# A change to a kernel

A Trainium2 kernel in raw Bass. Each change is traced through the code before it is run; then its result is given, and at the end why.

## The inputs

From the reference program:

~~~python
D_MODEL = 1024
BATCH = 1
SEQ = 1024
DEPTH = 2
GRID_W = 64
CTX_LEN = 256
N_GROUPS = 4
GROUP_W = D_MODEL // N_GROUPS
MIX_W = N_GROUPS * GROUP_W
N_H = 4
HEAD_DIM = GROUP_W // N_H
ROT_DIM = HEAD_DIM // 2
ROPE_THETA = 10000.0
Q_BLOCK = 128
DIFF_QK = HEAD_DIM // 2
MLA_Q_RANK = D_MODEL // 4
MLA_KV_RANK = D_MODEL // 8
MLA_NOPE = HEAD_DIM
MLA_ROPE = ROT_DIM
GLA_DK = HEAD_DIM // 2
GLA_GATE_RANK = 16
GLA_GATE_NORM = 16.0
RET_DK = HEAD_DIM // 2
CHUNK = 64
FFN_HIDDEN = -(-8 * D_MODEL // (3 * 256)) * 256
RMS_EPS = 1e-6
IN_SIZES = (
    N_H * 2 * DIFF_QK, N_H * 2 * DIFF_QK, N_H * HEAD_DIM,
    MLA_Q_RANK, MLA_KV_RANK, MLA_ROPE,
    N_H * GLA_DK, N_H * GLA_DK, N_H * HEAD_DIM, N_H * HEAD_DIM,
    GLA_GATE_RANK, GLA_GATE_RANK,
    N_H * RET_DK, N_H * RET_DK, N_H * HEAD_DIM, N_H * HEAD_DIM,
)
IN_WIDTH = sum(IN_SIZES)
IN_SPLITS = tuple(int(s) for s in np.cumsum(IN_SIZES)[:-1])
kernel_name = 'hybrid_parallel_group_dit_trunk'
def setup_inputs(seed: int = 0) -> dict:
    key = jax.random.key(seed)
    ks = jax.random.split(key, 22)
    def nrm(k, shape, s):
        return jax.random.normal(k, shape, jnp.float32) * s
    eps = 2.0 ** (-5.0 - np.arange(N_H))
    ret_logit = jnp.asarray(np.log((1.0 - eps) / eps).astype(np.float32))
    return {
        'x': nrm(ks[0], (BATCH, SEQ, D_MODEL), 1.0),
        'c': nrm(ks[1], (BATCH, D_MODEL), 1.0),
        'ctx': nrm(ks[2], (BATCH, CTX_LEN, D_MODEL), 1.0),
        'c_ctx': nrm(ks[3], (D_MODEL,), 1.0),
        'ada_w': nrm(ks[4], (DEPTH, D_MODEL, 6 * D_MODEL), 0.5 * D_MODEL ** -0.5),
        'ada_b': nrm(ks[5], (DEPTH, 6 * D_MODEL), 0.02),
        'norm_g': 1.0 + nrm(ks[6], (DEPTH, 4, D_MODEL), 0.02),
        'w_in': nrm(ks[7], (DEPTH, D_MODEL, IN_WIDTH), D_MODEL ** -0.5),
        'diff_lam': nrm(ks[8], (DEPTH, 4, DIFF_QK), 0.1),
        'diff_norm': 1.0 + nrm(ks[9], (DEPTH, HEAD_DIM), 0.02),
        'mla_q_norm': 1.0 + nrm(ks[10], (DEPTH, MLA_Q_RANK), 0.02),
        'mla_kv_norm': 1.0 + nrm(ks[11], (DEPTH, MLA_KV_RANK), 0.02),
        'mla_w_uq': nrm(ks[12], (DEPTH, MLA_Q_RANK, N_H * (MLA_NOPE + MLA_ROPE)), MLA_Q_RANK ** -0.5),
        'mla_w_ukv': nrm(ks[13], (DEPTH, MLA_KV_RANK, N_H * (MLA_NOPE + HEAD_DIM)), MLA_KV_RANK ** -0.5),
        'gla_w_gate': nrm(ks[14], (DEPTH, 2, GLA_GATE_RANK, N_H * GLA_DK), GLA_GATE_RANK ** -0.5),
        'gla_b_gate': nrm(ks[15], (DEPTH, 2, N_H * GLA_DK), 0.1),
        'gla_norm': 1.0 + nrm(ks[16], (DEPTH, HEAD_DIM), 0.02),
        'ret_decay': ret_logit + nrm(ks[17], (DEPTH, 2, N_H), 0.01),
        'ret_norm': 1.0 + nrm(ks[18], (DEPTH, HEAD_DIM), 0.02),
        'w_out': nrm(ks[19], (DEPTH, MIX_W, D_MODEL), MIX_W ** -0.5),
        'ffn_w_in': nrm(ks[20], (DEPTH, D_MODEL, 2 * FFN_HIDDEN), D_MODEL ** -0.5),
        'ffn_w_out': nrm(ks[21], (DEPTH, FFN_HIDDEN, D_MODEL), FFN_HIDDEN ** -0.5),
    }
def setup_inputs(seed=0):
    import zlib
    import numpy as np
    out = dict(_drawn_inputs(seed))
    spreads = {}
    factors = {'diff_lam': 5.914,
     'diff_norm': 8.0,
     'mla_q_norm': 8.0,
     'mla_kv_norm': 8.0,
     'gla_b_gate': 5.286,
     'gla_norm': 8.0,
     'ret_norm': 8.0}
    for name, (base, spread) in spreads.items():
        noise = np.random.default_rng([zlib.crc32(name.encode()), seed]).standard_normal(out[name].shape)
        drawn = base * np.exp(spread * noise) if base else spread * noise
        out[name] = jnp.asarray(drawn.astype(out[name].dtype))
    for name, factor in factors.items():
        out[name] = (out[name] * factor).astype(out[name].dtype)
    return out
~~~

## The kernel

This version passes the check below. Parts that the changes do not touch are left out, as marked.

~~~python
from contextlib import ExitStack
import concourse.bass as bass
from concourse import mybir
F32 = mybir.dt.float32
ALU = mybir.AluOpType
ACT = mybir.ActivationFunctionType
AX = mybir.AxisListType
P = 128
BANK = 512
D = 1024
KD = D // P
CTX, LAT = 256, 1024
N = CTX + LAT
NT = N // P
CT = CTX // P
DEPTH = 2
NH = 4
HD = 64
DK = 32
QR, KVR = 256, 128
MQ = HD + DK
GR = 16
CH = 64
NC = N // CH
# ... lines 25 to 34 left out
for _name, _size in SIZES:
    COL[_name] = IN_W
    IN_W += _size
# ... lines 38 to 45 stand in the diff
R_QKD = R_A
R_GR = R_QKD + 4 * N
R_QM = R_GR + 4 * N
R_KM = R_QM + 4 * N
R_VM = R_KM + 4 * N
# ... lines 51 to 57 stand in the diff
def build(nc, t):
    ctx = ExitStack()
    with ctx:
        def sb(name, shape):
            return ctx.enter_context(nc.sbuf_tensor(name, shape, F32))
        made = {}
        def sem(name):
            if name not in made:
                made[name] = ctx.enter_context(nc.semaphore(name))
            return made[name]
# ... lines 68 to 71 left out
        arena = sb("arena", [P, ARENA])
        def region(start, *dims, parts=P):
            size = 1
            for d in dims:
                size *= d
            assert start + size <= ARENA
            a = arena[0:parts, start:start + size]
            if len(dims) == 2:
                a = a.rearrange("p (a b) -> p a b", a=dims[0])
            if len(dims) == 3:
                a = a.rearrange("p (a b c) -> p a b c", a=dims[0], b=dims[1])
            if len(dims) == 4:
                a = a.rearrange("p (a b c d) -> p a b c d", a=dims[0], b=dims[1], c=dims[2])
            return a
        psum = ctx.enter_context(nc.psum_tensor("psum", [P, 8 * BANK], F32))
        def bank(b, n=BANK, parts=P):
            return psum[0:parts, b * BANK:b * BANK + n]
        ident = sb("ident", [P, P])
# ... lines 90 to 97 left out
        sil = sb("sil", [P, KD * 2])
# ... lines 99 to 124 left out
        def handover(who, eng):
            turn[who] += 1
            eng.drain().then_inc(sem("stage_done"), 1)
# ... lines 128 to 151 left out
        N_SQ, N_TMP, N_RS = R_A, R_A + 2 * N, R_A + 4 * N
# ... lines 153 to 158 left out
        def take(*dims, parts=P):
            size = 1
            for d in dims:
                size *= d
            _at[0] += size
            return region(_at[0] - size, *dims, parts=parts)
# ... lines 165 to 167 left out
        T_QN, T_QNT, T_GT = take(3, P), take(3, P), take(P, parts=2 * GR)
# ... lines 169 to 182 left out
        EST = [[take(3, CH) for p in range(2)] for d in range(2)]
        QBD = [[take(NH, CH) for p in range(2)] for d in range(2)]
        SCM = [take(NH, CH, parts=CH) for d in range(2)]
        UM = [take(NH, HD) for d in range(2)]
        STATE = [take(NH * HD) for d in range(2)]
        KDT = [take(P, parts=CH) for d in range(2)]
        _at[0] = R_H
        A_QD, A_QM = take(2, P), take(NH, P, parts=MQ)
        A_P = [take(N) for _ in range(2)]
        A_PT = [take(NT, P) for _ in range(2)]
        A_OUT = take(512)
        A_CM, A_NM, A_L, A_RL = take(3), take(MAPS), take(MAPS), take(MAPS)
# ... lines 195 to 199 left out
        _at[0] = R_A
        F_HM = [take(D) for _ in range(2)]
        F_SB = [take(512) for _ in range(2)]
# ... lines 203 to 215 stand in the diff
                        scm_ready1=1, pt_dve=1, att_kept=2, fin_kept_v0=1, fin_kept_v1=1, y_kept_v0=1, y_kept_v1=1,
                        up_done=2, fin_ready=1),
            "sp": dict(att_out=16),
# ... lines 219 to 224 left out
        def _(sp):
            free("sp", sp)
            for dst, name in ((ident, "c_ident"), (rope, "c_rope"), (heads, "c_heads"), (causal, "c_causal"),
                              (rel, "c_rel"), (steps, "c_steps"), (sil_in, "cond")):
                sp.dma_start(dst[:], t[name]).then_inc(sem("const_in"), 16)
# ... lines 230 to 237 stand in the diff
                                 (qnorm[:], t["q_norm"][l]), (kvnorm[:], t["kv_norm"][l]),
                                 (dec_in[:, 8:10], t["decay_col"][l]), (lam_v[:], t["lam"][l].partition_broadcast(P)),
                                 (dec_in[:, 0:8], t["decay"][l].partition_broadcast(P))):
# ... lines 241 to 244 left out
            def norm(i):
# ... lines 246 to 250 left out
                if n["y"] is not None:
                    last = n["pre"] is None
                    for k in range(KD):
                        sp.wait_ge(sem("x_new"), (i - 1) * KD + k + 1)
                        xk = region(X_AT, KD, N)[:, k, c0:N]
                        dst = t["out"][:, k, :] if last else xdram[:, k, c0:N]
# ... lines 257 to 259 left out
            def project(l):
                small(l)
                with sp.Fori(0, IN_CHUNKS // 2) as u:
                    for s in range(2):
                        sp.wait_ge(sem("in_made1"), l * 40 + u * 10 + 5 * (s + 1))
# ... lines 265 to 278 left out
            def scan(l, g):
                inst = 2 * l + g
                col = COL["rv" if g else "gv"]
                for a, b in SCANS:
                    with sp.Fori(0, (b - a) // 2) as pair:
                        i = a + 2 * pair
                        for p in range(2):
                            for d in range(2):
                                sp.wait_ge(sem(f"o_made{d}"), inst * NC + i + p + 1)
                                sp.dma_start(region(R_V + (2 * d + p) * 256, 256, parts=CH),
# ... lines 289 to 294 left out
                sp.wait_ge(sem("o_out"), 32 * (inst + 1))
                handover("sp", sp)
# ... lines 297 to 307 stand in the diff
                    sp.wait_ge(sem("att_out"), 16 * (base + count) + 16)
                handover("sp", sp)
            def finish(l):
                c0, count, base = fin_loop(l)
# ... lines 312 to 318 stand in the diff
                        for dst, src in ((F_HM[s][:, 0:512], rows(att)), (F_HM[s][:, 512:1024], rows(scans[0])),
                                         (F_SB[s], rows(scans[1])),
                                         (F_G[s][:, 0:256], rows(proj)[:, COL["gr"]:COL["gr"] + 256]),
                                         (F_G[s][:, 256:512], rows(proj)[:, COL["rg"]:COL["rg"] + 256])):
                            sp.dma_start(dst, src).then_inc(sem(f"fin_in{s}"), 16)
                handover("sp", sp)
            def columns(l, j):
                kk, w_at = (KD, R_A) if j == 0 else (KH, R_B)
# ... lines 327 to 332 left out
            def hidden(l):
                with sp.Fori(0, KH // 2) as u:
                    for s in range(2):
                        sp.wait_ge(sem(f"up_made{s}"), l * (KH // 2) + u + 1)
                        sp.dma_start(region(R_B + s * KD * 2 * P, KD * 2 * P), t["ffn_in"][l, 2 * u + s]
# ... lines 338 to 341 left out
            for l in range(DEPTH):
# ... lines 343 to 355 left out
        def _(pe):
            mm = nc.tensor.matmul
# ... lines 358 to 375 stand in the diff
                c0 = n["c0"]
                for pas in range((n["y"] is not None) + (n["pre"] is not None)):
                    if pas:
                        pe.wait_ge(sem("rstd_ready"), rs_count[i] + pas)
                    for k in range(KD):
                        at = sq_count[i] + pas * KD + k
                        pe.wait_ge(sem("sq_ready"), at + 1)
                        for c, w in spans(c0):
                            last = mm(psum[:, c - c0:c - c0 + w], ones[:], region(N_SQ, 2, N)[:, k % 2, c:c + w],
                                      start=(k == 0), stop=(k == KD - 1))
                        last.then_inc(sem("sq_read"), 1)
                handover("pe", pe)
            def project(l):
                h = region(R_H, KD, N)
                with pe.Fori(0, IN_CHUNKS // 2) as u:
                    for s in range(2):
                        w = region(R_A + s * KD * IN_C, KD, IN_C)
                        pe.wait_ge(sem(f"win_in{s}"), 16 * (l * (IN_CHUNKS // 2) + u + 1))
                        for tt in range(NT):
                            n, par = 5 * s + tt // 2, tt % 2
                            pe.wait_ge(sem(f"in_kept{par}"), l * 40 + u * 10 + n + 1)
                            for k in range(KD):
                                last = mm(bank(2 * par + n % 2, IN_C), h[:, k, tt * P:(tt + 1) * P], w[:, k, :],
                                          start=(k == 0), stop=(k == KD - 1))
                            last.then_inc(sem(f"in_made{par}"), 1)
                handover("pe", pe)
            def prepare(l):
                pe.wait_ge(sem("small_in"), 160 * (l + 1))
                with pe.Fori(0, NT // 2) as u:
                    for s in range(2):
# ... lines 406 to 409 left out
                        pe.wait_ge(sem("qn_ready"), T + 3)
                        pe.wait_ge(sem("kept0"), T + 1)
                        pe.wait_ge(sem("kept12"), T + 1)
# ... lines 413 to 421 left out
                        nc.tensor.transpose(bank(2)[0:2 * GR, 3 * P:4 * P], tile[:, COL["gf"]:COL["gf"] + 2 * GR], ident[:]
                                            ).then_inc(sem("turned1"), 1)
                        pe.wait_ge(sem("kept12"), T + 2)
                        pe.wait_ge(sem("mq_ready"), T + 1)
                        pe.wait_ge(sem("mk_ready"), T + 1)
# ... lines 427 to 429 left out
                        for d in range(2):
                            last = mm(bank(5)[:, d * P:(d + 1) * P], wgate[:, d, :], T_GT, start=True, stop=True)
                        last.then_inc(sem("made2"), 1)
                        pe.wait_ge(sem("mq_ready"), T + 2)
                        pe.wait_ge(sem("mk_ready"), T + 2)
                        pe.wait_ge(sem("kept6"), T + 1)
                        pe.wait_ge(sem("kept7"), T + 1)
                        for b, src in ((6, T_MQ), (7, T_MK)):
                            for h in range(NH):
                                last = nc.tensor.transpose(bank(b)[0:MQ, h * P:(h + 1) * P], src[:, h, :], ident[:])
                        last.then_inc(sem("turned3"), 1)
                handover("pe", pe)
            def scan(l, g):
                inst = 2 * l + g
                for a, b in SCANS:
                    with pe.Fori(0, (b - a) // 2) as pair:
                        i = a + 2 * pair
                        for p in range(2):
# ... lines 448 to 467 left out
                            for d in range(2):
                                for h in range(NH):
                                    last = mm(bank(4 + d, NH * HD, CH)[:, h * HD:(h + 1) * HD], SCM[d][:, h, :],
                                              V[d][p][:, h * HD:(h + 1) * HD], start=False, stop=(h == NH - 1),
                                              skip_group_check=True)
                                last.then_inc(sem(f"o_made{d}"), 1)
                handover("pe", pe)
            def attend(l):
                for first, count, base, segs, nk in att_loops(l):
                    pieces = spans(0) if nk == NT else [(0, CTX)]
                    with pe.Fori(0, count) as i:
                        M0 = (base + i) * MAPS
                        def scores(m):
# ... lines 481 to 486 left out
                            else:
                                q, k = A_QM[:, m - 8, :], region(R_KM, 4, N, parts=MQ)[:, m - 8, :]
                            for c, w in pieces:
                                mm(psum[:, c:c + w], q, k[:, c:c + w], start=True, stop=True,
                                   ).then_inc(sem("scored"), 1)
                        def turn_probs(m):
# ... lines 493 to 500 stand in the diff
                                                           A_P[m % 2][:, kt * P:(kt + 1) * P], ident[:])
                            last.then_inc(sem("turned"), 1)
                        def values(m):
# ... lines 504 to 508 left out
                            for kt in range(nk):
                                last = mm(bank(6 + m % 2, HD), A_PT[m % 2][:, kt, :], v[:, kt, h * HD:(h + 1) * HD],
                                          start=(kt == 0), stop=(kt == nk - 1))
                            last.then_inc(sem("pv_made"), 1)
                        for m in range(MAPS + 2):
                            if m < MAPS:
                                scores(m)
                            if 1 <= m <= MAPS:
# ... lines 517 to 540 stand in the diff
                src = region(src_at, kk, N)
                c0 = first_token(l, True)
                with pe.Fori(0, KD // 2) as u:
                    for s in range(2):
# ... lines 545 to 549 left out
                        for a, n in spans(c0):
                            for k in range(kk):
                                last = mm(psum[:, 3 * s * BANK + a - c0:3 * s * BANK + a - c0 + n], w[:, k, :],
                                          src[:, k, a:a + n], start=(k == 0), stop=(k == kk - 1))
                        last.then_inc(sem(f"y_made{s}"), 1)
                handover("pe", pe)
            def hidden(l):
                h = region(R_H, KD, N)
                c0 = first_token(l, True)
                with pe.Fori(0, KH // 2) as u:
                    for s in range(2):
# ... lines 561 to 563 left out
                        for half in range(2):
                            pe.wait_ge(sem("up_done" if half else "silu_done"), n + (2 if half else 1))
                            for a, c in spans(c0):
                                for k in range(KD):
                                    last = mm(psum[:, 3 * half * BANK + a - c0:3 * half * BANK + a - c0 + c],
                                              w[:, k, half, :], h[:, k, a:a + c], start=(k == 0), stop=(k == KD - 1))
                            last.then_inc(sem(f"up_made{s}" if half else "gate_made"), 1)
# ... lines 571 to 573 left out
            for l in range(DEPTH):
# ... lines 575 to 587 left out
        def _(act):
            activation = nc.scalar.activation
            free("act", act)
            act.wait_ge(sem("const_in"), 16 * 9)
# ... lines 592 to 597 stand in the diff
                c0 = n["c0"]
                at, rs = sq_count[i], rs_count[i]
                for pas, (src_at, last) in enumerate(([(n["y"], False)] if n["y"] is not None else []) +
# ... lines 601 to 613 left out
                    activation(r[:, c0:N], psum[:, 0:N - c0], ACT.Ln, scale=1.0 / D, bias=eps[:, 0:1])
                    act.drain()
# ... lines 616 to 625 left out
            def project(l):
                with act.Fori(0, IN_CHUNKS // 2) as u:
                    for s in range(2):
                        act.wait_ge(sem(f"proj_out{s}"), 16 * (l * 4 + u + 1))
                        for j in range(5):
                            n = 5 * s + j
                            act.wait_ge(sem("in_made0"), l * 40 + u * 10 + n + 1)
                            nc.scalar.copy(region(R_A + 2 * KD * IN_C + s * NT * IN_C, NT, IN_C)[:, 2 * j, :],
                                           bank(n % 2, IN_C)).then_inc(sem("in_kept0"), 1)
# ... lines 635 to 642 left out
            def prepare(l):
# ... lines 644 to 646 left out
                act.drain()
                activation(dec_t[:], dec_t[:], ACT.Ln, bias=1.0)
                activation(lam_e[:], lam_s[:], ACT.Exp).then_inc(sem("dec_ln"), 1)
                with act.Fori(0, NT // 2) as u:
                    for s in range(2):
# ... lines 652 to 657 left out
                        act.wait_ge(sem("turned1"), T + 2)
                        activation(qn[:, 0:QR], mq, ACT.Square, accum_out=T_SS[:, 0:1])
                        activation(qn[:, QR:QR + KVR], mkv, ACT.Square, accum_out=T_SS[:, 1:2])
                        act.drain()
                        activation(T_RS[:, 0:1], T_SS[:, 0:1], ACT.Ln, scale=1.0 / QR, bias=eps[:, 0:1])
                        activation(T_RS[:, 1:2], T_SS[:, 1:2], ACT.Ln, scale=1.0 / KVR, bias=eps[:, 0:1])
                        act.drain()
                        activation(T_RS[:], T_RS[:], ACT.Exp, scale=-0.5)
                        act.drain()
                        nc.scalar.mul(qn[:, 0:QR], mq, T_RS[:, 0:1])
                        nc.scalar.mul(qn[:, QR:QR + KVR], mkv, T_RS[:, 1:2]).then_inc(sem("qn_ready"), 1)
                        act.wait_ge(sem("turned1"), T + 3)
                        nc.scalar.copy(region(R_GR, 4, NT, P)[:, :, tok, :], bank(1).rearrange("p (j c) -> p j c", j=4))
                        act.wait_ge(sem("made2"), T + 1)
# ... lines 672 to 674 left out
                        nc.scalar.copy(T_GT, bank(2)[0:2 * GR, 3 * P:4 * P]).then_inc(sem("kept12"), 1)
                        act.wait_ge(sem("made2"), T + 2)
                        act.wait_ge(sem("turned3"), T + 1)
# ... lines 678 to 680 left out
                        for d in range(2):
                            last = activation(region(R_GZ, 2, NT, P)[:, d, tok, :], bank(5)[:, d * P:(d + 1) * P],
                                              ACT.Identity, bias=bgate[:, d:d + 1])
                        last.then_inc(sem("mk_ready"), 1)
                        act.wait_ge(sem("turned3"), T + 2)
                        nc.scalar.copy(region(R_KM, 4, NT, P, parts=MQ)[:, :, tok, :],
                                       bank(7, parts=MQ).rearrange("p (j c) -> p j c", j=4)).then_inc(sem("kept7"), 1)
                handover("act", act)
            def scan_factors(l, g):
                if g == 0:
# ... lines 691 to 693 left out
                    act.drain()
# ... lines 695 to 708 left out
                else:
                    act.wait_ge(sem("log_dec_ready"), l + 1)
                    for d in range(2):
# ... lines 712 to 716 left out
                        last = activation(dec_v[:, d, :], log_dec[:, 8 + d:9 + d].to_broadcast([P, NC]), ACT.Exp,
                                          scale=float(CH))
                    last.then_inc(sem("ret_factors"), 1)
                handover("act", act)
            def scan(l, g):
                inst = 2 * l + g
                for a, b in SCANS:
                    with act.Fori(0, (b - a) // 2) as pair:
                        i = a + 2 * pair
                        for p in range(2):
                            n = inst * NC + i + p
                            for d in range(2):
                                act.wait_ge(sem(f"kd_turned{d}"), n + 1)
                                act.wait_ge(sem(f"u_made{d}"), n + 1)
                                nc.scalar.copy(KDT[d], bank(2 + d, P, CH)).then_inc(sem(f"kd_kept{d}"), 1)
# ... lines 732 to 736 left out
            def attend(l):
                for first, count, base, segs, nk in att_loops(l):
                    keys = nk * P
                    with act.Fori(0, count) as i:
                        M0 = (base + i) * MAPS
                        for m in range(MAPS + 1):
                            if m < MAPS:
                                act.wait_ge(sem("max_ready"), M0 + m + 1)
                                act.wait_ge(sem("turned"), M0 + m + 1)
                                activation(A_P[m % 2][:, 0:keys], psum[:, 0:keys], ACT.Exp, bias=A_NM[:, m:m + 1],
                                           accum_out=A_L[:, m:m + 1]).then_inc(sem("exp_done"), 1)
                            if m >= 1:
                                act.wait_ge(sem("turned"), M0 + m - 1 + 3)
                                act.wait_ge(sem("pv_made"), M0 + m - 1 + 1)
                                w = 4 if nk == NT else 1
                                nc.scalar.copy(A_PT[(m - 1) % 2][:, 0:w, :].rearrange("p a b -> p (a b)"),
                                               bank(3, w * P)).then_inc(sem("pt_act"), 1)
                handover("act", act)
            def finish(l):
                c0, count, base = fin_loop(l)
                with act.Fori(0, count // 2) as u:
                    for s in range(2):
# ... lines 759 to 762 left out
                        activation(F_SQ, F_HM[s], ACT.Square).then_inc(sem("fin_sq"), 1)
                        activation(F_SG, F_G[s], ACT.Silu)
                        act.wait_ge(sem("fin_ss"), T + 1)
# ... lines 766 to 771 stand in the diff
                handover("act", act)
            def columns(l, j):
                c0 = first_token(l, True)
                dst = region(Y1 if j == 0 else R_H, KD, N)
                with act.Fori(0, KD // 2) as u:
                    for s in range(2):
                        act.wait_ge(sem(f"y_made{s}"), (2 * l + j) * (KD // 2) + u + 2)
                        for q, (a, n) in enumerate(spans(c0)):
                            if q != 1:
                                last = nc.scalar.copy(dst[:, 2 * u + s, a:a + n],
                                                      psum[:, 3 * s * BANK + a - c0:3 * s * BANK + a - c0 + n])
                        last.then_inc(sem(f"y_kept_a{s}"), 1)
# ... lines 784 to 810 left out
        def _(dve):
# ... lines 812 to 816 left out
            def keep_modulation(src, first, n_m):
                return v.tensor_tensor(mods_f[:, bass.ds(first, n_m), :], src.rearrange("p (m s) -> p m s", s=2),
                                       ada_b[:, bass.ds(first, n_m)].unsqueeze(2).to_broadcast([P, n_m, 2]), ALU.add)
            def with_gain(l, row, gain):
                for st in range(2):
                    m = mods_v[:, l, row, :, st]
                    if row % 3 == 1:
                        v.scalar_tensor_tensor(out=m, in0=m, scalar=1.0, in1=gains_v[:, l, gain, :], op0=ALU.add, op1=ALU.mult)
# ... lines 825 to 832 stand in the diff
            def norm(i):
                n = NORMS[i]
                c0 = n["c0"]
                x, h = region(X_AT, KD, N), region(R_H, KD, N)
                if n["y"] is not None:
                    y, r = region(n["y"], KD, N), region(N_RS, N)
                    dve.wait_ge(sem("rstd_ready"), rs_count[i] + 1)
                    for k in range(KD):
# ... lines 841 to 843 left out
                        dve.drain()
                        for st, a, b in streams(c0):
                            last = v.scalar_tensor_tensor(out=x[:, k, a:b], in0=tmp[:, a:b],
                                                          scalar=mods_v[:, n["layer"], n["gate"], k, st:st + 1],
                                                          in1=x[:, k, a:b], op0=ALU.mult, op1=ALU.add)
                        last.then_inc(sem("x_new"), 1)
# ... lines 850 to 857 left out
            def project(l):
                v.memset(wgate, 0.0).then_inc(sem("wgate_zero"), 1)
                with dve.Fori(0, IN_CHUNKS // 2) as u:
                    for s in range(2):
                        dve.wait_ge(sem(f"proj_out{s}"), 16 * (l * 4 + u + 1))
                        for j in range(5):
                            n = 5 * s + j
                            dve.wait_ge(sem("in_made1"), l * 40 + u * 10 + n + 11)
# ... lines 866 to 868 left out
            def rotate(out, x, scratch, tok, nh):
# ... lines 870 to 874 left out
                dve.drain()
                v.tensor_tensor(out[:, :, 0:half], xc[:, :, 0:half], xs[:, :, half:DK], ALU.subtract)
                return v.tensor_tensor(out[:, :, half:DK], xc[:, :, half:DK], xs[:, :, 0:half], ALU.add)
            def prepare(l):
# ... lines 879 to 882 left out
                dve.drain()
# ... lines 884 to 890 left out
                with dve.Fori(0, NT // 2) as u:
                    for s in range(2):
# ... lines 893 to 898 left out
                        dve.wait_ge(sem("turned1"), T + 2)
# ... lines 900 to 902 left out
                        dve.wait_ge(sem("turned1"), T + 3)
# ... lines 904 to 907 left out
                        dve.wait_ge(sem("turned3"), T + 1)
                        v.tensor_copy(T_MK[:, :, HD:MQ], T_RM.to_broadcast([P, NH, DK]))
                        dve.wait_ge(sem("made2"), T + 2)
# ... lines 911 to 913 left out
                        dve.wait_ge(sem("turned3"), T + 2)
# ... lines 915 to 918 left out
            def scan_factors(l, g):
# ... lines 920 to 922 left out
                if g == 0:
# ... lines 924 to 928 left out
                    dve.drain()
# ... lines 930 to 933 left out
                    dve.drain()
                    v.tensor_scalar(z, a, 1.0 / GATE_NORM, None, ALU.mult)
                    dve.drain()
                    x1, x2, x3 = (x.rearrange("p (c i) -> p c i", c=NC) for x in (T1, T2, T3))
                    for d in range(2):
# ... lines 939 to 942 left out
                        dve.drain()
                        if d == 0:
                            e, mid = x1, x1[:, :, CH // 2 - 1:CH // 2]
                        else:
                            v.tensor_tensor(la, T1, la, ALU.subtract)
                            dve.drain()
# ... lines 949 to 952 left out
                        dve.drain()
# ... lines 954 to 969 left out
            def scan(l, g):
# ... lines 971 to 974 left out
                for a, b in SCANS:
                    with dve.Fori(0, (b - a) // 2) as pair:
                        i = a + 2 * pair
                        for p in range(2):
# ... lines 979 to 985 left out
                            for d in range(2):
# ... lines 987 to 989 left out
                                dve.drain()
# ... lines 991 to 994 left out
            def attend(l):
                for first, count, base, segs, nk in att_loops(l):
                    pieces = spans(0) if nk == NT else [(0, CTX)]
                    with dve.Fori(0, count) as i:
                        M0 = (base + i) * MAPS
                        for m in range(MAPS + 2):
                            if m < MAPS:
# ... lines 1002 to 1004 left out
                                dve.drain()
                                v.tensor_reduce(A_NM[:, m:m + 1], A_CM[:, 0:len(pieces)], AX.X, ALU.max, negate=True
                                                ).then_inc(sem("max_ready"), 1)
                            if 1 <= m <= MAPS:
# ... lines 1009 to 1011 left out
                                v.tensor_copy(A_PT[(m - 1) % 2][:, w0:w1, :].rearrange("p a b -> p (a b)"),
                                              psum[:, 4 * BANK:4 * BANK + (w1 - w0) * P]).then_inc(sem("pt_dve"), 1)
                            if m >= 2:
# ... lines 1015 to 1019 left out
                                dve.drain()
                                if o < 8 and o % 2:
                                    v.tensor_tensor(rl, rl, neg_lam[:], ALU.mult)
                                    dve.drain()
# ... lines 1024 to 1027 left out
                                if o < 8 and o % 2:
                                    last = v.scalar_tensor_tensor(out=dst, in0=src, scalar=rl, in1=dst, op0=ALU.mult,
                                                                  op1=ALU.add)
# ... lines 1031 to 1046 stand in the diff
                dve.wait_ge(sem("outg_in"), 16 * (l + 1))
                v.tensor_scalar(F_OUTG[:, 0:256], F_OUTG[:, 0:256], 1.0 - lambda_init(l), None, ALU.mult)
                dve.drain()
                with dve.Fori(0, count // 2) as u:
                    for s in range(2):
# ... lines 1052 to 1063 left out
                        dve.drain()
                        v.tensor_tensor(hm[:, 0:256], hm[:, 0:256], F_OUTG[:, 0:256], ALU.mult)
                        v.tensor_tensor(hm[:, 512:1024], hm[:, 512:1024], F_OUTG[:, 512:1024], ALU.mult)
                        dve.drain()
                        v.tensor_tensor(hm[:, 512:1024], hm[:, 512:1024], F_SG, ALU.mult).then_inc(sem("fin_ready"), 1)
# ... lines 1069 to 1074 stand in the diff
                dst = region(Y1 if j == 0 else R_H, KD, N)
                a, n = spans(c0)[1]
                with dve.Fori(0, KD // 2) as u:
                    for s in range(2):
                        dve.wait_ge(sem(f"y_made{s}"), (2 * l + j) * (KD // 2) + u + 2)
                        v.tensor_copy(dst[:, 2 * u + s, a:a + n],
                                      psum[:, 3 * s * BANK + a - c0:3 * s * BANK + a - c0 + n]).then_inc(sem(f"y_kept_v{s}"), 1)
                handover("dve", dve)
            def hidden(l):
                c0 = first_token(l, True)
                with dve.Fori(0, KH // 2) as u:
                    for s in range(2):
# ... lines 1087 to 1089 left out
                        v.tensor_tensor(region(R_A, KH, N)[:, 2 * u + s, c0:N], region(R_B + 4 * KD * P + s * N, N)[:, c0:N],
                                        psum[:, 3 * BANK:3 * BANK + N - c0], ALU.mult).then_inc(sem("up_done"), 1)
# ... lines 1092 to 1108 left out
        def _(pool):
# ... lines 1110 to 1146 left out
def constants():
# ... lines 1148 to 1150 left out
    row, col = (tok // 64).astype(np.float32), (tok % 64).astype(np.float32)
# ... lines 1152 to 1164 left out
    c["c_causal"] = np.ascontiguousarray(np.broadcast_to(seen[:, :, None, :], (CH, 2, NH, CH))).reshape(CH, -1)
    c["c_rel"] = np.maximum(dist, 0).astype(np.float32).reshape(CH, -1)
    at = np.arange(CH, dtype=np.float32)
    edges = np.stack([at + 1, CH - 1 - at, CH - at, at])
    c["c_steps"] = np.ascontiguousarray(np.broadcast_to(edges.reshape(1, -1), (P, 4 * CH)))
    return c
def laid_out(i):
    import numpy as np
    a = {k: np.asarray(v) for k, v in i.items()}
    def on_parts(w, lead):
        s = w.shape
        w = w.reshape(s[:lead] + (s[lead] // P, P) + s[lead + 1:])
        return np.moveaxis(w, lead + 1, lead)
    def chunked(w, n_chunks):
        w = on_parts(w, 1)
        w = w.reshape(w.shape[:3] + (n_chunks, -1)).transpose(0, 3, 1, 2, 4)
        return np.ascontiguousarray(w).reshape(DEPTH, n_chunks, P, -1)
    r = constants()
    r["x"] = np.ascontiguousarray(on_parts(np.concatenate([a["ctx"][0], a["x"][0]], 0).T, 0))
# ... lines 1184 to 1194 stand in the diff
    g = on_parts(a["ffn_w_in"], 1).reshape(DEPTH, P, KD, 2, KH, P).transpose(0, 4, 1, 2, 3, 5)
    r["ffn_in"] = np.ascontiguousarray(g).reshape(DEPTH, KH, P, -1)
    r["w_uq"] = np.ascontiguousarray(on_parts(a["mla_w_uq"], 1))
    r["w_ukv"] = a["mla_w_ukv"]
    r["w_gate"] = np.ascontiguousarray(a["gla_w_gate"].transpose(0, 2, 1, 3))
    r["b_gate"] = np.ascontiguousarray(a["gla_b_gate"].transpose(0, 2, 1))
    r["q_norm"] = np.ascontiguousarray(a["mla_q_norm"].reshape(DEPTH, 2, P).transpose(0, 2, 1))
    r["kv_norm"] = a["mla_kv_norm"].reshape(DEPTH, P, 1)
    r["decay"] = a["ret_decay"].reshape(DEPTH, 8)
    r["decay_col"] = np.ascontiguousarray(np.repeat(a["ret_decay"].transpose(0, 2, 1), DK, 1))
    r["lam"] = a["diff_lam"].reshape(DEPTH, 4 * DK)
    one = np.ones((DEPTH, 256), np.float32)
# ... lines 1207 to 1221 left out
~~~

## The check

Each version is built for the chip and then run in the instruction-level simulator with its race detector on. The run must end, and the outputs must be finite and agree with the reference within bounds. A version can fail by a data race, a semaphore race, a deadlock, NaN or inf, wrong values, a read of memory that it has not written, or a refusal by the build. The simulator fills memory that was never written with NaN and refuses most reads of bytes that still belong to an earlier tile.

## Change 1, to the kernel above

~~~diff
--- before.py
+++ after.py
@@ -38,8 +38,8 @@
 IN_CHUNKS = 8
 IN_C = IN_W // IN_CHUNKS
 ADA_FIRST = 2 * KD
-ADA_M0 = 4
-ADA_M = 5
+ADA_M = BANK // P
+ADA_T = 2
 MAPS = 3 * NH
 R_H = 0
 R_A = KD * N
@@ -51,7 +51,7 @@
 R_VD = R_VM + NT * 256
 R_GZ = R_VD + NT * 256
 R_B = R_GZ + 2 * N
-ARENA = R_B + 2 * ADA_M * D
+ARENA = R_B + 9800
 def lambda_init(layer):
     import math
     return 0.8 - 0.6 * math.exp(-0.3 * layer)
@@ -203,13 +203,16 @@
         F_G = [take(512) for _ in range(2)]
         F_SQ, F_SG, F_OUTG = take(D), take(512), take(D)
         F_SS, F_RS = take(16), take(16)
+        ADA_ROWS0 = region(R_B, ADA_FIRST * P, parts=2)
+        F_ADA = [take(ADA_T, KD, BANK) for _ in range(2)]
+        F_ROWS = take(ADA_T * BANK, parts=2)
         def fin_loop(l):
             return (0, NT, 0) if l == 0 else (CT, NT - CT, NT // 2)
         FREE = {
-            "pe": dict(ada_made=1, in_made1=10, turned1=2, made2=1, turned3=1, o_made0=2, o_made1=2,
+            "pe": dict(rows_made=2, rows_turned=1, in_made1=10, turned1=2, made2=1, turned3=1, o_made0=2, o_made1=2,
                        u_made0=1, u_made1=1, scored=1, turned=2, pv_made=2, fin_turned0=1, fin_turned1=1, y_made0=1,
                        y_made1=1, up_made0=1, up_made1=1),
-            "act": dict(in_kept0=2, qn_ready=2, kept12=1, mk_ready=1, kept7=1, kd_kept0=1, kd_kept1=1, o_kept0=1,
+            "act": dict(rows_kept=1, in_kept0=2, qn_ready=2, kept12=1, mk_ready=1, kept7=1, kd_kept0=1, kd_kept1=1, o_kept0=1,
                         o_kept1=1, exp_done=1, pt_act=1, fin_kept_a0=1, fin_kept_a1=1, y_kept_a0=1, y_kept_a1=1,
                         silu_done=1, proj_out0=16, proj_out1=16),
             "dve": dict(ada_kept=1, in_kept1=2, roped=2, kept0=1, mq_ready=1, kept6=1, scm_ready0=1,
@@ -230,8 +233,8 @@
             for dst, name in ((gains, "norm_g"), (ada_b, "ada_b")):
                 sp.dma_start(dst[:], t[name]).then_inc(sem("const_in"), 16)
             def first_modulation():
-                for c in range(ADA_FIRST // ADA_M0):
-                    sp.dma_start(region(R_H + c * ADA_M0 * D, ADA_M0 * D), t["ada_w0"][c]).then_inc(sem(f"ada0_in{c}"), 16)
+                for c in range(ADA_FIRST // ADA_M):
+                    sp.dma_start(region(R_H + c * ADA_M * D, ADA_M * D), t["ada_w"][c]).then_inc(sem(f"ada0_in{c}"), 16)
                 handover("sp", sp)
             def small(l):
                 for dst, src in ((wuq, t["w_uq"][l]), (wukv, t["w_ukv"][l]), (bgate[:], t["b_gate"][l]),
@@ -297,11 +300,6 @@
             def attend(l):
                 for first, count, base, _, nk in att_loops(l):
                     with sp.Fori(0, count) as i:
-                        if l == 0 and nk == NT:
-                            sp.wait_ge(sem("ada_made"), i + 1)
-                            for s in range(2):
-                                sp.dma_start(region(R_B + s * ADA_M * D, ADA_M * D), t["ada_w"][2 * i + s]
-                                             ).then_inc(sem("ada_in"), 16)
                         sp.wait_ge(sem("att_kept"), (base + i) * MAPS + MAPS + 2)
                         sp.dma_start(att.rearrange("(t p) c -> p t c", p=P)[:, first + i, :], A_OUT
                                      ).then_inc(sem("att_out"), 16)
@@ -312,7 +310,14 @@
                 sp.dma_start(F_OUTG, t["out_g"][l].partition_broadcast(P)).then_inc(sem("outg_in"), 16)
                 with sp.Fori(0, count // 2) as u:
                     for s in range(2):
+                        if l == 0:
+                            sp.wait_ge(sem("rows_made"), 2 * u + s + 1)
                         sp.wait_ge(sem(f"fin_turned{s}"), base + u + 1)
+                        if l == 0:
+                            for j in range(ADA_T):
+                                sp.dma_start(F_ADA[s][:, j, :, :].rearrange("p k n -> p (k n)"),
+                                             t["ada_w"][ADA_FIRST // ADA_M + ADA_T * (2 * u + s) + j]
+                                             ).then_inc(sem(f"ada_in{s}"), 16)
                         tok = c0 + 2 * u + s
                         def rows(a):
                             return a.rearrange("(t p) c -> p t c", p=P)[:, tok, :]
@@ -358,18 +363,21 @@
             free("pe", pe)
             pe.wait_ge(sem("const_in"), 16 * 9)
             pe.wait_ge(sem("const_set"), 1)
-            def modulation_columns(out, w, n_m):
+            def modulation_rows(b, w):
+                for k in range(KD):
+                    last = mm(bank(b, parts=2), sil[:, 2 * k:2 * k + 2], w[:, k, :], start=(k == 0), stop=(k == KD - 1))
+                return last
+            def modulation_turn(b, rows, n_m):
                 for m in range(n_m):
-                    for k in range(KD):
-                        last = mm(out[:, 2 * m:2 * m + 2], w[:, m, k, :], sil[:, 2 * k:2 * k + 2],
-                                  start=(k == 0), stop=(k == KD - 1))
+                    last = nc.tensor.transpose(bank(b)[:, 2 * m:2 * m + 2], rows[:, m * P:(m + 1) * P], ident[0:2, 0:2])
                 return last
             def first_modulation():
                 pe.wait_ge(sem("sil_ready"), 1)
-                for c in range(ADA_FIRST // ADA_M0):
+                for c in range(ADA_FIRST // ADA_M):
                     pe.wait_ge(sem(f"ada0_in{c}"), 16)
-                    modulation_columns(bank(0)[:, 2 * ADA_M0 * c:2 * ADA_M0 * (c + 1)],
-                                       region(R_H + c * ADA_M0 * D, ADA_M0, KD, P), ADA_M0).then_inc(sem("ada0_made"), 1)
+                    modulation_rows(c, region(R_H + c * ADA_M * D, KD, BANK)).then_inc(sem("ada0_made"), 1)
+                pe.wait_ge(sem("ada0_kept"), ADA_FIRST // ADA_M)
+                modulation_turn(4, ADA_ROWS0, ADA_FIRST).then_inc(sem("ada0_turned"), 1)
                 handover("pe", pe)
             def norm(i):
                 n = NORMS[i]
@@ -493,8 +501,6 @@
                             pe.wait_ge(sem("exp_done"), M0 + m + 2)
                             pe.wait_ge(sem("pt_act"), M0 + m + 1)
                             pe.wait_ge(sem("pt_dve"), M0 + m + 1)
-                            if m == 0 and l == 0 and nk == NT:
-                                pe.wait_ge(sem("ada_kept"), i + 1)
                             for kt in range(nk):
                                 b, j = (3 + kt // 4, kt % 4) if nk == NT else (3 + kt, 0)
                                 last = nc.tensor.transpose(bank(b)[:, j * P:(j + 1) * P],
@@ -517,24 +523,29 @@
                                 turn_probs(m - 1)
                             if m >= 2:
                                 values(m - 2)
-                        if l == 0 and nk == NT:
-                            pe.wait_ge(sem("ada_in"), 32 * (i + 1))
-                            for s in range(2):
-                                last = modulation_columns(bank(3)[:, 2 * ADA_M * s:2 * ADA_M * (s + 1)],
-                                                          region(R_B + s * ADA_M * D, ADA_M, KD, P), ADA_M)
-                            last.then_inc(sem("ada_made"), 1)
                 handover("pe", pe)
             def finish(l):
                 c0, count, base = fin_loop(l)
                 with pe.Fori(0, count // 2) as u:
                     for s in range(2):
+                        if l == 0:
+                            pe.wait_ge(sem(f"ada_in{s}"), 16 * ADA_T * (u + 1))
+                            pe.wait_ge(sem("rows_kept"), 2 * u + s + 1)
+                            for j in range(ADA_T):
+                                last = modulation_rows(4 + j, F_ADA[s][:, j])
+                            last.then_inc(sem("rows_made"), 1)
                         pe.wait_ge(sem("fin_ready"), 2 * base + 2 * u + s + 2)
+                        if l == 0:
+                            pe.wait_ge(sem("rows_kept"), 2 * u + s + 2)
+                            pe.wait_ge(sem("ada_kept"), 2 * u + s + 1)
                         pe.wait_ge(sem(f"fin_kept_a{s}"), base + u + 1)
                         pe.wait_ge(sem(f"fin_kept_v{s}"), base + u + 1)
                         for k in range(KD):
                             last = nc.tensor.transpose(bank(2 * s + k // 4)[:, (k % 4) * P:(k % 4 + 1) * P],
                                                        F_HM[s][:, k * P:(k + 1) * P], ident[:])
                         last.then_inc(sem(f"fin_turned{s}"), 1)
+                        if l == 0:
+                            modulation_turn(6, F_ROWS, ADA_T * ADA_M).then_inc(sem("rows_turned"), 1)
                 handover("pe", pe)
             def columns(l, j):
                 kk, w_at, src_at = (KD, R_A, R_H) if j == 0 else (KH, R_B, R_A)
@@ -592,6 +603,10 @@
             act.wait_ge(sem("const_set"), 1)
             activation(sil[:], sil_in[:], ACT.Silu).then_inc(sem("sil_ready"), 1)
             def first_modulation():
+                for c in range(ADA_FIRST // ADA_M):
+                    act.wait_ge(sem("ada0_made"), c + 1)
+                    nc.scalar.copy(ADA_ROWS0[:, c * BANK:(c + 1) * BANK], bank(c, parts=2)
+                                   ).then_inc(sem("ada0_kept"), 1)
                 handover("act", act)
             def norm(i):
                 n = NORMS[i]
@@ -766,6 +781,10 @@
                         activation(F_RS, F_SS, ACT.Ln, scale=1.0 / HD, bias=eps[:, 0:1])
                         act.drain()
                         activation(F_RS, F_RS, ACT.Exp, scale=-0.5).then_inc(sem("fin_rs"), 1)
+                        if l == 0:
+                            act.wait_ge(sem("rows_made"), 2 * u + s + 3)
+                            act.wait_ge(sem("rows_turned"), 2 * u + s + 1)
+                            nc.scalar.copy(F_ROWS, psum[0:2, 4 * BANK:(4 + ADA_T) * BANK]).then_inc(sem("rows_kept"), 1)
                         act.wait_ge(sem(f"fin_turned{s}"), base + u + 2)
                         nc.scalar.copy(region(R_H, KD, NT, P)[:, 0:4, tok, :],
                                        bank(2 * s).rearrange("p (j c) -> p j c", j=4)).then_inc(sem(f"fin_kept_a{s}"), 1)
@@ -825,8 +844,8 @@
                     else:
                         v.tensor_tensor(m, m, gains_v[:, l, gain, :], ALU.mult)
             def first_modulation():
-                dve.wait_ge(sem("ada0_made"), ADA_FIRST // ADA_M0)
-                keep_modulation(bank(0, 2 * ADA_FIRST), 0, ADA_FIRST)
+                dve.wait_ge(sem("ada0_turned"), 1)
+                keep_modulation(bank(4, 2 * ADA_FIRST), 0, ADA_FIRST)
                 dve.drain()
                 with_gain(0, 1, 0)
                 handover("dve", dve)
@@ -1031,16 +1050,6 @@
                                 else:
                                     last = v.tensor_scalar(dst, src, rl, None, ALU.mult)
                                 last.then_inc(sem("att_kept"), 1)
-                        if l == 0 and nk == NT:
-                            dve.wait_ge(sem("ada_made"), i + 2)
-                            keep_modulation(bank(3, 4 * ADA_M), ADA_FIRST + 2 * ADA_M * i, 2 * ADA_M
-                                            ).then_inc(sem("ada_kept"), 1)
-                if l == 0:
-                    dve.drain()
-                    for ll in range(DEPTH):
-                        for row, gain in ((1, 0), (2, 1), (4, 2), (5, 3)):
-                            if (ll, row) != (0, 1):
-                                with_gain(ll, row, gain)
                 handover("dve", dve)
             def finish(l):
                 c0, count, base = fin_loop(l)
@@ -1069,6 +1078,17 @@
                         dve.wait_ge(sem(f"fin_turned{s}"), base + u + 2)
                         v.tensor_copy(region(R_H, KD, NT, P)[:, 4:8, tok, :],
                                       bank(2 * s + 1).rearrange("p (j c) -> p j c", j=4)).then_inc(sem(f"fin_kept_v{s}"), 1)
+                        if l == 0:
+                            dve.wait_ge(sem("rows_turned"), 2 * u + s + 2)
+                            n_m = ADA_T * ADA_M
+                            keep_modulation(bank(6, 2 * n_m), ADA_FIRST + n_m * (2 * u + s), n_m
+                                            ).then_inc(sem("ada_kept"), 1)
+                if l == 0:
+                    dve.drain()
+                    for ll in range(DEPTH):
+                        for row, gain in ((1, 0), (2, 1), (4, 2), (5, 3)):
+                            if (ll, row) != (0, 1):
+                                with_gain(ll, row, gain)
                 handover("dve", dve)
             def columns(l, j):
                 c0 = first_token(l, True)
@@ -1184,11 +1204,7 @@
     r["cond"] = np.ascontiguousarray(on_parts(np.stack([a["c"][0], a["c_ctx"]], 1), 0)).reshape(P, -1)
     r["norm_g"] = np.ascontiguousarray(a["norm_g"].reshape(DEPTH, 4, KD, P).transpose(3, 0, 1, 2)).reshape(P, -1)
     r["ada_b"] = np.ascontiguousarray(a["ada_b"].reshape(DEPTH, 6 * KD, P).transpose(2, 0, 1)).reshape(P, -1)
-    ada = on_parts(a["ada_w"], 1).reshape(DEPTH, P, KD, 6 * KD, P).transpose(0, 3, 1, 2, 4)
-    ada = ada.reshape(DEPTH * 6 * KD, P, D)
-    def loads(w, n_m):
-        return np.ascontiguousarray(w.reshape(-1, n_m, P, D).transpose(0, 2, 1, 3)).reshape(-1, P, n_m * D)
-    r["ada_w0"], r["ada_w"] = loads(ada[:ADA_FIRST], ADA_M0), loads(ada[ADA_FIRST:], ADA_M)
+    r["ada_w"] = chunked(a["ada_w"], 6 * KD // ADA_M).reshape(-1, P, KD * BANK)
     r["w_in"] = chunked(a["w_in"], IN_CHUNKS)
     r["w_out"] = chunked(a["w_out"], KD)
     r["ffn_out"] = chunked(a["ffn_w_out"], KD)
~~~

### Trace

1. Hunks in the diff's order.
 - Constants: `ADA_M` becomes 4, `ADA_T = 2`, `ADA_M0` goes.
 - `ARENA` becomes `R_B + 9800` instead of `R_B + 10240`.
 - New buffers: `ADA_ROWS0`, `F_ADA[0..1]`, `F_ROWS`. `FREE` gains `rows_made=2`, `rows_turned=1`, `rows_kept=1` and loses `ada_made`.
 - sp `first_modulation`: four loads from `t["ada_w"]`.
 - sp `attend`: the ada loads go. sp `finish`: they appear on `ada_in0/1`.
 - pe: `modulation_rows`, `modulation_turn`; banks 0 to 3 then 4 at the start; banks 4, 5, 6 in `finish`. The attend block and its `ada_kept` wait go.
 - act: copies to `ADA_ROWS0` and `F_ROWS`.
 - dve: `keep_modulation` reads bank 4, later bank 6; the `with_gain` block moves from `attend` to `finish`.
 - host: `ada_w` is laid out by `chunked`.

2. Do the load counts cover everything? `6 * KD // ADA_M` is 12 per layer, 24 loads in all. The first stage takes 0 to 3. `finish(0)` has count 10, so u runs 0..4. The index is 4 + 2*(2u+s) + j: first trip 4, 5; middle trip (u=2, s=0) 12, 13; last trip (u=4, s=1) 22, 23. `keep_modulation` starts at 16 + 8T, with last range 88..95 of 96. Every column is filled exactly once.

3. Does the host layout match `w[:, k, :]`? `on_parts(w, 1)` gives (2,128,8,6144). The reshape to (2,128,8,12,512) and the transpose give (2,12,128,8,512), so each load is [128, 8*512] with k outermost. That matches `region(..., KD, BANK)` and `F_ADA[s][:, j]`. Load c holds column tiles 4c..4c+3. Layer 1 starts at load 12, tile 48, the same flat order as `ada_b`.

4. Shapes of the new matmuls. Stationary `sil[:, 2k:2k+2]` is [128,2], moving is [128,512], and the output is [2,512] in one bank, fp32. In `modulation_turn` the input is [2,128], the identity `ident[0:2, 0:2]` and the output [128,2], consistent with out = in.T @ identity. Row s goes to column 2m+s, which is what `"p (m s) -> p m s"` reads. `cond` stacks c then c_ctx on the last axis, so the order of s is unchanged.

5. Accumulation bits: does one group clear another's open sum? The Trainium skill's PSUM page says a first matmul clears bits, not data, over the bank for the quadrants written. Each group of eight k steps finishes before another starts in that bank. Later transposes in bank 4 or 6 clear only bits, and no sum is open there when they run. Closed.

6. First modulation. PE fills banks c = 0..3 and increments `ada0_made`. ACT waits for c+1 and copies bank c into `ADA_ROWS0` columns 512c, then increments `ada0_kept`. PE then waits for `ADA_FIRST // ADA_M` = 4, so all four copies have completed before 16 transposes read the 2048 columns. Bank 4 columns 0..31 are read by DVE after `ada0_turned` ≥ 1. ACT reads bank c while PE writes bank c+1 at the earliest, so no bank is shared. Weights occupy arena 0..16384, as before; `ADA_ROWS0` is at R_B = 38400. The identity is covered by PE's `const_in` wait for 144.

7. Arena. R_A = 10240. The finish buffers before the new ones add 2048+1024+1024+1024+512+1024+32 = 6688. `F_ADA` adds 16384 and `F_ROWS` 1024, ending at 10240+24096 = 34336, below R_B. Does this cover live data? It lies over QKD, GR, QM, KM, VM and part of VD. Their users are the prepare, scan and attention stages, while `finish` reloads its inputs from `att`, `scans` and `proj` in DRAM. `finish` writes only `R_H` outside this area.

8. Does the smaller arena break something at R_B? `ffn_out` columns take 2*22*128 = 5632; `hidden` takes 4096+2560 = 6656. The prepare and factor takes are partly left out, so their sum cannot be formed; the printed lines show no use above 9800. A total that was too large would trip the `assert` in `region`. That remains a small risk.

9. `F_ADA` slots, with T = 2u+s. `rows_made` starts at 2. sp waits for T+1: T=0 and T=1 pass on the free credit, T=2 needs 3, which is PE's increment after trip 0. At T=9 it needs 10, meaning trip 7 is done. So slot s is overwritten only after its previous reader's last matmul.
 Could two pairs of DMAs blur `ada_in{s}`? PE waits for 32(u+1), the total of all issued for that slot. The next pair is gated by `rows_made`, which follows that wait. Partial increments of a later pair cannot fill it.

10. Banks 4, 5 and `F_ROWS`. PE waits for `rows_kept` ≥ T+1 (credit 1, so copy T-1 is complete), writes banks 4 and 5, and raises `rows_made` to T+3. ACT waits for T+3 and for `rows_turned` ≥ T+1, so transposes T-1 are done reading `F_ROWS`. The source `psum[0:2, 2048:3072]` is exactly banks 4 and 5, a legal ACT read. PE then waits for `rows_kept` ≥ T+2 before transposing. At T=9 the values are 10, 12, 10, 11, and all are reached.

11. Bank 6. PE's `ada_kept` ≥ T+1 has DVE's credit of 1, then each trip's increment. DVE reads after `rows_turned` ≥ T+2, whose increment sits on the last of eight transposes. Writer and reader never overlap. Banks 0 to 3 stay with the `fin_turned` transposes.

12. Is there a cycle? In trip T, PE waits for `fin_ready` (DVE, from ACT's `fin_sq` and `fin_rs`), then for `rows_kept` T+2. ACT's copy comes after `fin_rs` and before its `fin_turned` wait, and needs only PE's rows of T and turn of T-1. DVE's `rows_turned` wait comes after its `fin_turned` copy, and PE issues the turn without needing anything later from DVE. sp's trip 2 needs PE rows 0 only. If ACT's copy stood after its `fin_turned` wait this would lock; it does not.

13. Removed block in `attend`. PE, DVE and sp ada code leave together, with the `ada_made` credit. Bank 3 is then written only by `turn_probs`, guarded by `pt_act` and `pt_dve`. `ada_kept` has no increment before `finish`, so its count begins at 1 as step 11 assumes.

14. Is a modulation needed before `finish(0)` ends? Norm 0 uses layer 0's rows 0 and 1, the first 16 tiles. The others serve norms after the output projection. `with_gain` runs after `dve.drain()` and before DVE's handover, each row once, with (0,1) excluded. The drain orders it behind DVE's own writes. How handover waits is left out; each printed stage ends with it.

15. Weighing. Every new producer and consumer pair has a counted wait with matching credit, and the values are the same products arranged differently. The riskiest access is the sp DMA overwriting `F_ADA[s]`, closed by `sp.wait_ge(sem("rows_made"), 2 * u + s + 1)`. The residual doubts are the unseen arena takes above R_B and builder limits. The forecast is that the version passes.

Verdict before the run: it passes the check (chance of passing: 89 in 100).

### Result

The version passed the check.

## Why change 1 passed

A near version failed with a data race:

~~~text
RaceCondition: Single-core race (core 0)
WRITE(arena) without proper synchronization with prior op WRITE(arena) that updates ada0_in2 to 16, but this WRITE only waited on ada0_in2 >= 0. The prior op is SDMA packets on HWDGE queue of SP (qSPDynamicHW) engines 0,1,2,3,4,5,6,7,8,9,10,11,12,13,14,15 (#11 on engine 0).
Prior Instruction I-64 :  SP DMACopy out=[dt.float32@arena_set+8192:[[48200, 128], [1, 4096]]] in=[dt.float32@in_ada_w_set+1048576:[[4096, 128], [1, 4096]]] queue=qSPDynamicHW mode=Copy oob_is_err=True cce_op=AluOpType.bypass single_packet=False ant_dge_precooked=True  update:S[ada0_in2]+=16
[cut]
~~~

From that version to this one (the hunks that bear on the fault; 3 others are left out):

~~~diff
--- before.py
+++ after.py
@@ -204,4 +204,5 @@
         F_SQ, F_SG, F_OUTG = take(D), take(512), take(D)
         F_SS, F_RS = take(16), take(16)
+        ADA_ROWS0 = region(R_B, ADA_FIRST * P, parts=2)
         F_ADA = [take(ADA_T, KD, BANK) for _ in range(2)]
         F_ROWS = take(ADA_T * BANK, parts=2)
@@ -376,5 +378,5 @@
                     modulation_rows(c, region(R_H + c * ADA_M * D, KD, BANK)).then_inc(sem("ada0_made"), 1)
                 pe.wait_ge(sem("ada0_kept"), ADA_FIRST // ADA_M)
-                modulation_turn(4, region(R_A, ADA_FIRST * P, parts=2), ADA_FIRST).then_inc(sem("ada0_turned"), 1)
+                modulation_turn(4, ADA_ROWS0, ADA_FIRST).then_inc(sem("ada0_turned"), 1)
                 handover("pe", pe)
             def norm(i):
@@ -603,5 +606,5 @@
                 for c in range(ADA_FIRST // ADA_M):
                     act.wait_ge(sem("ada0_made"), c + 1)
-                    nc.scalar.copy(region(R_A, ADA_FIRST * P, parts=2)[:, c * BANK:(c + 1) * BANK], bank(c, parts=2)
+                    nc.scalar.copy(ADA_ROWS0[:, c * BANK:(c + 1) * BANK], bank(c, parts=2)
                                    ).then_inc(sem("ada0_kept"), 1)
                 handover("act", act)
~~~

The place most likely to break was the landing buffer for the first modulation's rows. Sync loads four weight chunks of 4096 columns from `R_H` = 0. They are in flight together, each with its own `ada0_in{c}`, and end at column 16384. ACT copies bank c after `ada0_made` ≥ c+1, which shows only that chunks 0..c have landed.

The passing version sets `ADA_ROWS0 = region(R_B, ADA_FIRST * P, parts=2)`. It covers 38400..40448, clear of every chunk.

The near version copied into `region(R_A, ADA_FIRST * P, parts=2)`, columns 10240..12288. That is the upper half of chunk 2 (8192..12288) on partitions 0 and 1. The message names chunk 2's load, `arena_set+8192` with 4096 columns and `ada0_in2`, and a second write that waited only on `ada0_in2 >= 0`. Its text is cut. Likely it is the ACT copy for c = 0, which depends only on `ada0_in0`. Copies for c = 0 and 1 could also be overwritten by the load, or could spoil chunk 2's weights before PE reads them; those values are not run.

The deciding rule comes from the message and the DMA page: a load's writes are shown to have landed by its full semaphore count, and here nothing that the ACT copy for c = 0 waits for shows that of chunk 2. The three hunks left out of the comparison are not printed, so nothing is claimed about them.

On a chip. No chip run of this version is shown, and a pass in the simulator leaves that open.

The trace in hindsight. The forecast was right. Step 6 decided it: weights at 0..16384, `ADA_ROWS0` at 38400, copies counted before the 16 transposes.

Step 12 is false in "sp's trip 2 needs PE rows 0 only". There u = 1 and s = 0, so sp also waits for `fin_turned0` ≥ 2, which is trip 0's transposes on PE. Those come before PE needs trip 2's data, so there is still no cycle.

Step 15 ranked the `F_ADA` overwrite as riskiest; the near run puts the risk at the rows buffer, which step 6 had closed.

Step 8's doubt about unseen takes above `R_B` is settled for the build and simulator by the pass. Steps 7, 8 and 14 leaned on left-out lines: stage users, takes and the handover wait.

To carry over. When a staging buffer is placed in an arena while several loads are in flight, compare its column range with every load still pending, and check that its first write waits for each one it overlaps, not just for the load already consumed.
